# A change to a kernel

A Trainium2 kernel in raw Bass. Each change is traced through the code before it is run; then its result is given, and at the end why.

## The inputs

From the reference program:

~~~python
D_MODEL = 2048
BATCH = 1
SEQ = 256
DEPTH = 2
DEC_BATCH = 8
DEC_SEQ = 8
PAST_LEN = 2048
PAGE_SIZE = 128
MIX_WIDTH = D_MODEL
SB_HEAD_DIM = 64
SB_WIDTH = MIX_WIDTH // 4
SB_HEADS = SB_WIDTH // SB_HEAD_DIM
SB_BLOCK = 128
SB_BIAS_NEAR = -4.0
SB_BIAS_FAR = -10.0
SSD_HEAD_DIM = 64
SSD_WIDTH = MIX_WIDTH // 2
SSD_HEADS = SSD_WIDTH // SSD_HEAD_DIM
SSD_GROUPS = 2
SSD_STATE = 128
SSD_CONV = 4
SSD_CHUNK = 128
SSD_CONV_DIM = SSD_WIDTH + 2 * SSD_GROUPS * SSD_STATE
POOL_WIDTH = MIX_WIDTH - SB_WIDTH - SSD_WIDTH
POOL_WINDOWS = (2, 4, 8, 16)
POOL_GROUPS = len(POOL_WINDOWS)
POOL_GROUP_DIM = POOL_WIDTH // POOL_GROUPS
POOL_HIST = max(POOL_WINDOWS) - 1
D_FF = ((8 * D_MODEL // 3 + 255) // 256) * 256
FFN_CONV = 3
RMS_EPS = 1e-6
SPLITS = (SB_WIDTH, 2 * SB_WIDTH, 3 * SB_WIDTH,
          3 * SB_WIDTH + SSD_WIDTH,
          3 * SB_WIDTH + SSD_WIDTH + SSD_CONV_DIM,
          3 * SB_WIDTH + SSD_WIDTH + SSD_CONV_DIM + SSD_HEADS)
~~~

The reference program's inputs, by name, type and shape:

~~~text
x_prompt: float32 [1, 256, 2048]
x_sample: float32 [8, 8, 2048]
cache_k: float32 [2, 160, 128, 8, 64]
cache_v: float32 [2, 160, 128, 8, 64]
page_table: int32 [8, 16]
state_ssm: float32 [2, 8, 16, 64, 128]
state_ssm_conv: float32 [2, 8, 3, 1536]
state_pool: float32 [2, 8, 15, 512]
state_ffn_conv: float32 [2, 8, 2, 5632]
norm1: float32 [2, 2048]
w_in: float32 [2, 2048, 4624]
sb_bias: float32 [2, 8]
ssd_conv_w: float32 [2, 4, 1536]
ssd_conv_b: float32 [2, 1536]
dt_bias: float32 [2, 16]
a_log: float32 [2, 16]
d_skip: float32 [2, 16]
ssd_norm: float32 [2, 1024]
pool_w: float32 [2, 4, 128, 128]
pool_scale: float32 [2, 512]
w_out: float32 [2, 2048, 2048]
norm2: float32 [2, 2048]
w_gate: float32 [2, 2048, 5632]
w_up: float32 [2, 2048, 5632]
ffn_conv_w: float32 [2, 3, 5632]
ffn_conv_b: float32 [2, 5632]
w_down: float32 [2, 5632, 2048]
final_norm: float32 [2048]
~~~

## The kernel

This version passes the check below. Parts that the changes do not touch are left out, as marked.

~~~python
import concourse.bass as bass
from concourse import mybir
from collections import namedtuple
from contextlib import ExitStack
from itertools import count
F32 = mybir.dt.float32
F32R = mybir.dt.float32r
I32 = mybir.dt.int32
ALU = mybir.AluOpType
ACT = mybir.ActivationFunctionType
AX = mybir.AxisListType
ds = bass.ds
P = 128
D = 2048
DEPTH = 2
SEQ = 256
NB = 8
NT = 8
PAST = 2048
PAGE = 128
PAGES = PAST // PAGE
SAMP = NB * NT
TOK = SEQ + SAMP
KT = D // P
SBW = 512
SBH = 8
SBT = SBW // P
DH = 64
SSW = 1024
SSH = 16
SST = SSW // P
NG = 2
NS = 128
CVD = SSW + 2 * NG * NS
CVT = CVD // P
CVK = 4
POOLW = 512
PLT = POOLW // P
WINS = (2, 4, 8, 16)
PH = 15
FF = 5632
FT = FF // P
FK = 3
EPS = 1e-6
DTC = 3 * SBW + SSW + CVD
XPC = DTC + SSH
ZC = 3 * SBW
XBC = ZC + SSW
NEG = -1.0e30
PARTS = (16, 16, 12)
B_QKV, B_XBC, B_Z, B_XP, B_OUT = 0, 3, 6, 8, 9
B_PART = []
_b = 13
for _t in PARTS:
    B_PART.append((_b, _b + _t // 2))
    _b += _t // 2 + 4
BODIES = _b
PAIRS = NB // 2
CHUNKS = 4 * PAIRS
CPAGES = 4
RING = 8
GROUPS = 2 * CHUNKS
M_IN, M_MIX = 1, 2
MEETS = 2
TAILS = 32 + 2 * 64 + 32
MIX = {0: ("b", 0), 1: ("x", 0, 0), 2: ("x", 0, 1), 3: ("cum", 0), 4: ("dec",), 5: ("ctail", 0),
       6: ("c", 0, 0), 7: ("c", 0, 1), 8: ("c", 0, 2), 9: ("c", 0, 3), 10: ("ctail", 1), 11: ("y", 0, 0),
       12: ("ctail", 2), 13: ("y", 0, 1), 14: ("ptail", 0), 15: ("y", 0, 2), 16: ("ptail", 1), 17: ("y", 0, 3),
       19: ("s", 0), 20: ("s", 1), 21: ("s", 2), 22: ("s", 3),
       23: ("b", 1), 24: ("x", 1, 0), 25: ("x", 1, 1), 26: ("cum", 1), 27: ("pool", 0), 28: ("pool", 1), 29: ("pool", 2),
       30: ("c", 1, 0), 31: ("c", 1, 1), 32: ("c", 1, 2), 33: ("c", 1, 3), 34: ("n", 0),
       35: ("y", 1, 0), 36: ("n", 1), 37: ("y", 1, 1), 38: ("y", 1, 2), 39: ("pool", 3), 40: ("y", 1, 3),
# ... lines 73 to 84 stand in the diff
USE = {step: (i % 2, i // 2) for i, (slot, step) in enumerate(sorted(MIX.items()))}
USES = tuple(sum(b == bank for b, _ in USE.values()) for bank in range(2))
C_N1, C_N2, C_CW, C_CB, C_SN, C_PS = 0, 16, 32, 80, 92, 100
C_FW, C_FB, NPAR = 104, 236, 280
K_ID, K_GE, K_LE, K_ONE, K_NEG, K_SLE, K_SONE, K_SNEG, K_CNT, K_SEQ, K_HEAD, K_TOK, NCON = (
    0, 128, 256, 384, 512, 896, 960, 1024, 1088, 1152, 1160, 1162, 1194)
Views = namedtuple("Views", "hh hl qkv q k v z v_tok hbuf za prow plrow crow k_tok rn an kT wz lq zn rz wq o_rows y y_lo"
                            " y_hi out0 xw s_seq snew seg cs csS cbm ptailP bm sel p1 p2 pdiff fh fl")
def build(nc, a, o):
    with ExitStack() as ctx:
        at = [16512]
        def sb_at(name, shape, dt, offset):
            return nc.alloc_sbuf_tensor_at(name, shape, dt, offset=offset)
        def size(shape):
            n = 4
            for s in shape[1:]:
                n *= s
            return n
        def sb(name, shape, dt=F32):
            off = at[0]
            at[0] += (size(shape) + 31) // 32 * 32
            return sb_at(name, shape, dt, off)
        def sem(name):
            return ctx.enter_context(nc.semaphore(name))
        x = sb("x", [P, KT, TOK])
        hh_at = at[0]
        hh = sb("hh", [P, KT, TOK], F32R)
        hl_at = at[0]
        hl = sb("hl", [P, KT, TOK], F32R)
        ah_at = at[0]
        ah = sb("ah", [P, KT, TOK], F32R)
        al_at = at[0]
        al = sb("al", [P, KT, TOK], F32R)
        raw_at = at[0]
        raw = sb("raw", [P, 4, 8, 256])
        w_at = at[0]
        wh = sb("wh", [P, 2, 8, 256], F32R)
        wl = sb("wl", [P, 2, 8, 256], F32R)
        con = sb("con", [P, NCON])
        tok_m = sb("tok_m", [P, SBT, 2, NT])
        neg_m = sb("neg_m", [P, PAIRS * SAMP])
        head_m = sb("head_m", [P, 2])
        hot_m = sb("hot_m", [P, SBH])
        eights = sb("eights", [P, 2, 16])
        places = sb("places", [P, 4, NT])
        par = sb("par", [P, NPAR])
        hbias = sb("hbias", [P, SBH])
        hot = sb("hot", [P, SBH])
        hb = sb("hb", [P, 1])
        dskip = sb("dskip", [P, SST])
        skips = sb("skips", [P, SSH])
        dtb = sb("dtb", [SSH, 2])
        cend = sb("cend", [SSH, 10])
        ext_at = at[0]
        ext = sb("ext", [P, 2, SEQ + CVK - 1 + NB * (NT + CVK - 1)])
        rstd = sb("rstd", [P, TOK])
        hist_at = at[0]
        hist_c = sb("hist_c", [P, CVT, 24])
        tail_c = sb("tail_c", [P, CVT, 27])
        wdt_at = at[0]
        wdt_raw = sb("wdt_raw", [P, KT, SSH])
        wdt_hi = sb("wdt_hi", [P, KT, SSH], F32R)
        wdt_lo = sb("wdt_lo", [P, KT, SSH], F32R)
        dtT = sb("dtT", [SSH, 2, TOK])
        pages = sb("pages", [1, NB * PAGES], I32)
        xc_at = at[0]
        xc = sb("xc", [P, CVT, TOK])
        xp_at = at[0]
        XPL = SEQ + PH + NB * (NT + PH)
        xp = sb("xp", [P, PLT, XPL])
        assert at[0] <= nc.sbuf_usable_end, at[0]
        wnT = sb_at("wnT", [SAMP, PAIRS, P], F32, wdt_at)
        sn = sb_at("sn", [P, PAIRS * SAMP], F32, wdt_at + 2048)
        sp = sb_at("sp", [P, 2, 384], F32, wdt_at)
        kT1 = sb_at("kT1", [P, SBT, 512], F32, w_at + 16384)
        kring = sb_at("kring", [P, RING, SBW], F32, raw_at)
        sq2 = [sb_at("sq0", [P, 512], F32, raw_at + 16384), sb_at("sq1", [P, 512], F32, raw_at + 18432)]
        qp = sb_at("qp", [P, PAIRS, 2, SBT, 32], F32, raw_at + 20480)
        vring = sb_at("vring", [P, RING, SBW], F32, w_at)
        xtok = sb_at("xtok", [P, SSW + NG * NS], F32, raw_at + 24576)
# ... lines 165 to 314 left out
            for dst, src in (
                (prow[0:16, 0, :], wrow("norm1", l, "(t p) -> t p")),
                (prow[16:32, 0, :], wrow("norm2", l, "(t p) -> t p")),
                (prow[32:80, 0, :], wrow("ssd_conv_w", l, "k (t p) -> (k t) p")),
                (prow[80:92, 0, :], wrow("ssd_conv_b", l, "(t p) -> t p")),
                (prow[92:100, 0, :], wrow("ssd_norm", l, "(t p) -> t p")),
                (prow[100:104, 0, :], wrow("pool_scale", l, "(t p) -> t p")),
                (prow[0:88, 1, :], wrow("ffn_conv_w", l, "k (t p) -> (k t) p")[0:88, :]),
                (prow[0:44, 2, :], wrow("ffn_conv_w", l, "k (t p) -> (k t) p")[88:132, :]),
                (prow[44:88, 2, :], wrow("ffn_conv_b", l, "(t p) -> t p")),
            ):
                eng.dma_start(dst, src).then_inc(par_loaded, 16)
            eng.dma_start(wdt_raw[:], a["w_in"].rearrange("l (k p) n -> l p k n", p=P)[l, :, :, DTC:DTC + SSH]
                          ).then_inc(wdt_loaded, 16)
        def written(eng, l, *step):
            b, n = USE[step]
            eng.wait_ge(mix_mm[b], l * USES[b] + (n + 1))
        def read(eng, l, *step):
            b, n = USE[step]
            eng.wait_ge(mix_read[b], l * USES[b] + (n + 1))
        def tokens(blk):
            return (blk * P, P) if blk < 2 else (SEQ, SAMP)
        def wrow(name, l, rows):
            return a[name][l].rearrange(rows, p=P)
        @block.sync
        def _(sync):
            def unit(l, body, s, w, row, rows, col):
                sync.wait_ge(lo_done, (l * BODIES + body) * 8 + (2 * s + 2))
                alone(sync)
                sync.dma_start(raw[:, s, 0:rows, :],
                               w.rearrange("l (k p) n -> l p k n", p=P)[l, :, row:row + rows, ds(col, 256)]
                               ).then_inc(raw_loaded[s], 16)
            def body(l, b, w, row, rows, col0, col1, w1=None):
                for s in range(4):
                    unit(l, b, s, w if s < 2 or w1 is None else w1, row + (s % 2) * rows, rows,
                         col0 if s < 2 else col1)
            def x_in(h):
                cols = slice(h * (D // 2), (h + 1) * (D // 2))
                for c in range(2):
                    sync.dma_start(xin[c][h][:], a["x_prompt"][0, c * P:(c + 1) * P, cols]).then_inc(x_loaded[h], 16)
                sync.dma_start(xin[2][h][0:SAMP, :], a["x_sample"].rearrange("b t d -> (b t) d")[:, cols]
                               ).then_inc(x_loaded[h], 16)
            for l in range(DEPTH):
                s_seq = views[l].s_seq
                if l == 0:
                    x_in(0)
                    for s in range(4):
                        unit(l, B_QKV, s, a["w_in"], 8 * (s % 2), 8, 256 * (s // 2))
                        if s == 0:
                            x_in(1)
                    sync.dma_start(pages[:], a["page_table"].rearrange("b p -> (b p)").unsqueeze(0)
                                   ).then_inc(pages_loaded, 16)
                    sync.wait_ge(pages_loaded, 16)
                with sync.Fori(0 if l else 1, 3) as i:
                    body(l, i + B_QKV, a["w_in"], 0, 8, i * 512, i * 512 + 256)
                with sync.Fori(0, 3) as i:
                    body(l, i + B_XBC, a["w_in"], 0, 8, i * 512 + XBC, i * 512 + (XBC + 256))
                with sync.Fori(0, 2) as i:
                    body(l, i + B_Z, a["w_in"], 0, 8, i * 512 + ZC, i * 512 + (ZC + 256))
                body(l, B_XP, a["w_in"], 0, 8, XPC, XPC + 256)
                def state_in(i):
                    if i == 0:
                        written(sync, l, "y", 1, 3)
                    elif i < 4:
                        read(sync, l, "y", 2, 3)
                    else:
                        sync.wait_ge(s_stored[i % 4], l * 32 + 16)
                    sync.dma_start(s_seq[i % 4][:], a["state_ssm"][l, i].rearrange("(j e) p n -> (e p) j n", e=2)
                                   ).then_inc(s_loaded[i % 4], 16)
                for q in range(CHUNKS):
                    for k in range(RING):
                        slot = RING * (q - 1) + k
                        if q == 0:
                            sync.wait_ge(lo_done, (l * BODIES + B_XP + 1) * 8 + 2 * (k // 4) + 2)
                        else:
                            sync.wait_ge(k_T, l * (CHUNKS * 8) + (slot + 1))
                        at_page = (q // 4 * 2 + k // 4) * PAGES + 4 * (3 - q % 4) + k % 4
                        page = sync.value_load(pages[0:1, at_page:at_page + 1], min_val=0,
                                               max_val=a["cache_k"].shape[1] - 1)
                        sync.dma_start(kring[:, k, :], a["cache_k"][l, page].rearrange("s h d -> s (h d)")
# ... lines 395 to 402 stand in the diff
                                state_in(i)
                def out_unit(s, i):
                    unit(l, B_OUT if i is None else i + B_OUT, s, a["w_out"], 8 - 8 * (s % 2), 8,
                         (0 if i is None else i * 512) + 256 * (s // 2))
                def first_out(s):
                    unit(l, B_OUT, s, a["w_out"], (8, 8, 0, 0)[s], 8, 256 * (s % 2))
                sync.wait_ge(k_T, l * (CHUNKS * 8) + CHUNKS * 8 - 4)
                first_out(0)
                sync.wait_ge(k_T, l * (CHUNKS * 8) + CHUNKS * 8)
                first_out(1)
                sync.wait_ge(q_mm, l * GROUPS + GROUPS)
                sync.wait_ge(q_arg, l * CHUNKS + CHUNKS)
                first_out(2)
                for eng in ("pe", "dve", "pool"):
                    sync.wait_ge(at_stage[eng], stage(l, M_MIX))
                first_out(3)
                with sync.Fori(1, 4) as i:
                    for s in range(4):
                        out_unit(s, i)
                t0 = 0
                for part, tiles in enumerate(PARTS):
                    up, down = B_PART[part]
                    with sync.Fori(0, tiles // 2) as i:
                        body(l, i + up, a["w_gate"], 0, 8, i * 256 + t0 * P, i * 256 + t0 * P, a["w_up"])
                    if part == 2 and l + 1 < DEPTH:
                        body_done(sync, l, B_PART[1][1] + 3)
                        params_in(sync, l + 1)
                    with sync.Fori(0, 4) as i:
                        body(l, i + down, a["w_down"], t0, tiles // 2, i * 512, i * 512 + 256)
                    t0 += tiles
            for n in range(6):
                c, h = n // 2, n % 2
                T, cols = tokens(c)[1], slice(h * (D // 2), (h + 1) * (D // 2))
                sync.wait_ge(scaled_out[("dve", "act")[h]], c + 1)
                dst = o["y_prompt"][0, c * P:(c + 1) * P, :] if c < 2 else o["y_sample"].rearrange("b t d -> (b t) d")
                sync.dma_start(dst[:, cols], xout[0:T, c, cols]).then_inc(last_stored, 16)
            sync.wait_ge(last_stored, 6 * 16)
        @block.gpsimd
        def _(pool):
            pool.dma_start(con[:, 0:K_NEG], a["con"][:, 0:K_NEG]).then_inc(ident_loaded, 16)
            pool.dma_start(con[:, K_NEG:], a["con"][:, K_NEG:]).then_inc(con_loaded, 16)
            steps = count(1)
            def settled():
                pool.wait_ge(pool_step, next(steps))
            def square(buf, g, last=KT // 2 - 1):
                two = x[:, 2 * g:2 * g + 2, :]
                mm = pool.tensor_tensor(buf[:, 2:4, :] if g else buf[:, 0:2, :], two, two, ALU.mult)
                if g:
                    pool.drain()
                    mm = pool.tensor_tensor(buf[:, 0:2, :], buf[:, 0:2, :], buf[:, 2:4, :], ALU.add)
                    pool.drain()
                if g == last:
                    mm.then_inc(squares, 1)
            def histories_in(l):
                for dst, src in (
                    (views[l].crow[0][:], a["state_ssm_conv"][l].rearrange("b k c -> (b k) c")[:, 0:CVD // 2]),
                    (views[l].crow[1][:], a["state_ssm_conv"][l].rearrange("b k c -> (b k) c")[:, CVD // 2:]),
                    (views[l].plrow[:], a["state_pool"][l].rearrange("b k c -> (b k) c")),
                    (hbias[:], a["sb_bias"][l].unsqueeze(0).broadcast_to([P, SBH])),
                    (skips[:], a["d_skip"][l].unsqueeze(0).broadcast_to([P, SSH])),
                    (dtb[:, 0:1], a["dt_bias"][l].unsqueeze(1)),
                    (dtb[:, 1:2], a["a_log"][l].unsqueeze(1)),
                ):
                    pool.dma_start(dst, src).then_inc(rows_loaded, 16)
            histories_in(0)
            pool.wait_ge(pages_loaded, 16)
            pool.wait_ge(con_loaded, 16)
            for l in range(DEPTH):
                (hh, hl, sb_qkv, q, k, v, z, v_tok, hbuf, za, prow, plrow, crow, k_tok, rn, an, kT, wz, lq, zn, rz, wq, o_rows,
                 y, y_lo, y_hi, out0, xw, s_seq, snew, seg, cs, csS, cbm, ptailP, bm, sel, p1, p2, pdiff, fh, fl) = views[l]
                meet(pool, "pool", stage(l, M_IN))
                pool.dma_start(sel[:], a["sel"]).then_inc(sel_loaded, 16)
                pool.wait_ge(k_tok_out, l * 3 + 3)
                pool.wait_ge(v_tok_out, l * 3 + 3)
                for name, src in (("k", k_tok), ("v", v_tok)):
                    pool.dma_start(o[f"new_{name}_prompt"][l, 0].rearrange("(c p) h d -> p c (h d)", p=P),
                                   src[:, 0:2, :]).then_inc(kv_stored, 16)
                    pool.dma_start(o[f"new_{name}_sample"][l].rearrange("b t h d -> (b t) (h d)"),
                                   src[0:SAMP, 2, :]).then_inc(kv_stored, 16)
                def value_in(q, k):
# ... lines 483 to 545 left out
                def state_rows(i):
                    if i >= 2:
                        written(pool, l, "N", i - 2, 1)
# ... lines 549 to 552 left out
                def state_out(i):
                    read(pool, l, "N", i, 0)
                    read(pool, l, "N", i, 1)
# ... lines 556 to 561 left out
                for qn in range(CHUNKS + 3):
                    for k in range(8):
# ... lines 564 to 575 left out
                        for blk in range(3):
                            if slot == SLOT["cum", blk] + 2:
                                weighted_x(blk)
                        if slot == SLOT["ctail", 2] + 1:
                            conv_tails_out()
                        if slot == SLOT["ptail", 1] + 1:
                            pool_tails_out()
                        for blk in range(2):
                            if slot == SLOT["y", blk, 3] + 1:
                                gate(blk)
                        if slot == SLOT["n", 1] + 1:
# ... lines 587 to 590 left out
                        for i in range(NB):
                            if slot == SLOT["N", i, 1] + 1:
                                state_out(i)
                            if slot == SLOT["T", i, 1] + 1:
# ... lines 595 to 631 left out
        def _(act):
# ... lines 633 to 711 left out
            for l in range(DEPTH):
# ... lines 713 to 794 left out
                def step(s):
                    if s not in MIX:
                        return
                    kind, *at = MIX[s]
                    b, bank = USE[MIX[s]][0], ps[MIX_BANKS[USE[MIX[s]][0]]]
                    if kind == "s":
                        h = at[0]
                        written(act, l, *MIX[s])
# ... lines 803 to 806 left out
                    elif kind == "pool":
                        written(act, l, *MIX[s])
                        act.activation(hh[:, SBT + SST + at[0], :], bank[:, 0:TOK], ACT.Copy,
                                       scale=par[:, C_PS + at[0]:C_PS + at[0] + 1]).then_inc(p_hi, 1)
                    elif kind == "T":
                        i, h = at
                        written(act, l, *MIX[s])
                        if i >= 2 and h == 0:
                            written(act, l, "Y", i - 2)
# ... lines 816 to 834 left out
                def norm_y(s):
                    if s == SLOT["sum", 1] + 1:
                        act.wait_ge(y_ms, l + 1)
                        act.activation(rstd[:], rstd[:], ACT.Sqrt).then_inc(y_root, 1)
                    t = s - (SLOT["sum", 1] + 4)
# ... lines 840 to 842 left out
                def out_high(s):
                    act.wait_ge(raw_loaded[s], (l * BODIES + B_OUT + 1) * 16)
                    if s == 0:
                        written(act, l, "N", 7, 1)
# ... lines 847 to 855 left out
                for qn in range(CHUNKS + 3):
                    for k in range(8):
# ... lines 858 to 873 left out
                        if MIX.get(8 * qn + k - 1, ("",))[0] == "c":
                            exponentials(*MIX[8 * qn + k - 1][1:])
                        for blk in range(3):
                            if 8 * qn + k == SLOT["cum", blk] + 1:
# ... lines 878 to 933 left out
        def _(pe):
# ... lines 935 to 1017 left out
            for l in range(DEPTH):
# ... lines 1019 to 1186 left out
                def step(s):
                    if s not in MIX:
                        return
                    kind, *at = MIX[s]
                    b, n = USE[MIX[s]]
# ... lines 1192 to 1277 left out
                    elif kind == "Y":
# ... lines 1279 to 1285 left out
                    elif kind == "N":
# ... lines 1287 to 1294 left out
                    elif kind == "sum":
# ... lines 1296 to 1386 left out
        def _(dve):
# ... lines 1388 to 1557 left out
            for l in range(DEPTH):
# ... lines 1559 to 1736 left out
                def step(s):
                    if s not in MIX:
                        return
                    kind, *at = MIX[s]
                    b, bank = USE[MIX[s]][0], ps[MIX_BANKS[USE[MIX[s]][0]]]
                    if kind in ("s", "T"):
                        return
                    written(dve, l, *MIX[s])
# ... lines 1745 to 1757 left out
                    elif kind == "b":
                        dve.tensor_copy(xtok[0:T, SSW:], bank[0:T, 0:256])
                        dve.tensor_copy(tk[0:T, 0:2, :], bank[0:T, 256:288].rearrange("p (i h) -> p i h", i=2)
                                        ).then_inc(mix_read[b], 1)
                        dve.drain()
                    elif kind == "x":
                        j = at[1]
                        dve.tensor_tensor(xtok[0:T, 512 * j:512 * j + 512].rearrange("p (h d) -> p h d", h=8),
                                          bank[0:T, :].rearrange("p (h d) -> p h d", h=8),
                                          tk[0:T, 0, 8 * j:8 * j + 8].unsqueeze(2).broadcast_to([T, 8, DH]), ALU.mult
                                          ).then_inc(mix_read[b], 1)
                    elif kind == "cum":
                        dve.tensor_scalar(tk[0:T, 2, :], bank[0:T, 0:16], -1.0, None, ALU.mult)
                        dve.tensor_copy(tk[0:T, 4, :], bank[0:T, 0:16])
                        dve.drain()
                        dve.tensor_tensor(tk[0:T, 3, :], bank[0:T, 16:32], tk[0:T, 2, :], ALU.add)
                        le = tri_le if blk < 2 else con[0:T, K_SLE:K_SLE + T]
                        dve.tensor_tensor(cbm[0:T, :, 0:T], bank[0:T, P:P + 2 * T].rearrange("p (g t) -> p g t", g=2),
                                          le.unsqueeze(1).broadcast_to([T, NG, T]), ALU.mult).then_inc(mix_read[b], 1)
                    elif kind == "y":
                        j = at[1]
                        for i in range(2):
                            mm = dve.scalar_tensor_tensor(y[:, 2 * j + i, cols], xc[:, 2 * j + i, cols],
                                                          dskip[:, 2 * j + i:2 * j + i + 1],
                                                          bank[:, i * T:(i + 1) * T], ALU.mult, ALU.add)
                        mm.then_inc(mix_read[b], 1)
                    elif kind == "n":
                        h = at[0]
                        for j in range(4 * h, 4 * h + 4):
                            mm = dve.scalar_tensor_tensor(snew[:, j, :], snat[:, j, :], dec[:, j, 1:2],
                                                          bank[:, (j % 4) * NS:(j % 4 + 1) * NS], ALU.mult, ALU.add)
                        mm.then_inc(mix_read[b], 1)
                    elif kind == "ctail":
                        dve.tensor_copy(ctail[:, 512 * at[0]:512 * at[0] + 512], bank[0:27, :]).then_inc(mix_read[b], 1)
                    elif kind == "ptail":
                        rows = (PH, NB * PH)[at[0]]
                        dve.tensor_copy((ptailP, ptail)[at[0]][0:rows, :], bank[0:rows, :]).then_inc(mix_read[b], 1)
                    elif kind == "dec":
                        dve.tensor_copy(dec[:], bank[:, 0:80].rearrange("p (j c) -> p j c", j=SST)
                                        ).then_inc(mix_read[b], 1)
                    elif kind == "pool":
                        g = at[0]
                        dve.wait_ge(p_hi, l * PLT + g + 1)
                        dve.scalar_tensor_tensor(pool_lo[:, g, :], bank[:, 0:TOK], par[:, C_PS + g:C_PS + g + 1],
                                                 hh[:, SBT + SST + g, :].bitcast(F32), ALU.mult, ALU.subtract
                                                 ).then_inc(mix_read[b], 1)
                    elif kind == "Y":
                        i = at[0]
                        v5 = bank[:, 0:128].rearrange("p (j e t) -> p j e t", j=SST, e=2)
                        for e in range(2):
                            r = slice(DH * e, DH * e + DH)
                            dst = y[r, :, SEQ + i * NT:SEQ + (i + 1) * NT]
                            mm = dve.tensor_tensor(dst, dst, v5[r, :, e, :], ALU.add)
                        mm.then_inc(mix_read[b], 1)
                    elif kind == "N":
                        i, h = at
                        dst = s_seq[i % 4][:, 4 * h:4 * h + 4, :]
                        if h == 0:
                            dve.wait_ge(s_decayed, l * NB + i + 1)
                        dve.tensor_tensor(dst, dst, bank[:].rearrange("p (j n) -> p j n", j=4), ALU.add
                                          ).then_inc(mix_read[b], 1)
                    elif kind == "sum":
                        cols = slice(0, SEQ) if at[0] == 0 else slice(SEQ, TOK)
                        mm = dve.tensor_scalar(rstd[:, cols], bank[:, cols], 1.0 / SSW, EPS, ALU.mult, ALU.add)
                        mm.then_inc(mix_read[b], 1)
                        if at[0] == 1:
                            dve.drain().then_inc(y_ms, 1)
                def head_weights(blk, j):
                    T, n = tokens(blk)[1], 4 * blk + j
                    dve.wait_ge(c_exp, l * 12 + n + 1)
                    mm = dve.scalar_tensor_tensor(seg[n % 4][0:T, :, 0:T], seg[n % 4][0:T, :, 0:T], 1.0,
                                                  cbm[0:T, j // 2, 0:T].unsqueeze(1).broadcast_to([T, 4, T]),
                                                  ALU.min, ALU.mult)
                    if blk:
                        read(dve, l, "c", blk, j)
                        t0 = tokens(blk)[0]
                        dst = cs[j][:] if blk == 1 else csS[:, 4 * j:4 * j + 4, :]
                        mm = dve.tensor_tensor(dst, dst, xc[:, SST + NG + j // 2, t0:t0 + T].unsqueeze(1).broadcast_to(
                            [P, 4, T]), ALU.mult)
                    mm.then_inc(c_w, 1)
# ... lines 1838 to 1843 stand in the diff
                        dve.drain()
                        dve.tensor_tensor(z[:, 0:4, cols], z[:, 0:4, cols], z[:, 4:8, cols], ALU.add).then_inc(y_sq_s, 1)
                    if s == SLOT["sum", 1] + 2:
                        dve.wait_ge(y_root, l + 1)
                        dve.reciprocal(rstd[:], rstd[:])
                        dve.drain()
                    t = s - (SLOT["sum", 1] + 3)
                    if 0 <= t < SST:
                        dve.scalar_tensor_tensor(y[:, t, :], y[:, t, :], par[:, C_SN + t:C_SN + t + 1], rstd[:],
                                                 ALU.mult, ALU.mult).then_inc(y_normed, 1)
                    t = s - (SLOT["sum", 1] + 5)
                    if 0 <= t < SST:
                        dve.wait_ge(y_high, l * SST + t + 1)
                        dve.tensor_tensor(y_lo[:, t, :], y[:, t, :], y_hi[:, t, :].bitcast(F32), ALU.subtract)
                def out_lo(s):
                    if s == 0:
                        written(dve, l, "N", 7, 1)
                        dve.wait_ge(s_decayed, l * NB + NB)
                    if s == 1:
                        dve.wait_ge(snew_stored, l * 16 + 16)
                    for h in range(2):
                        dve.wait_ge(hi_done, (l * BODIES + B_OUT) * 8 + (2 * s + h + 1))
                        dve.tensor_tensor(out0[s][1][:, 4 * h:4 * h + 4, :], raw[:, s, 4 * h:4 * h + 4, :],
                                          out0[s][0][:, 4 * h:4 * h + 4, :].bitcast(F32), ALU.subtract).then_inc(lo_done, 1)
                for qn in range(CHUNKS + 3):
                    for k in range(8):
                        slot = 8 * qn + k
                        for s, at_ in enumerate(((CHUNKS, 1), (CHUNKS, 6), (CHUNKS + 2, 7))):
                            if (qn, k) == at_:
                                out_lo(s)
                        if qn < CHUNKS and k % 2 == 0:
                            key_copy(qn, k + 1)
                        if slot == 0:
                            prompt_low()
                        if slot == 1:
                            new_arguments()
                        if slot == 4:
                            new_sums()
                        if slot == 5:
                            dve.memset(wz[:], 0.0)
                            dve.drain().then_inc(wz_zero, 1)
                        if slot == SLOT["y", 0, 0]:
                            dve.wait_ge(kv_stored, l * 64 + 64)
                        if k == 3 and 1 <= qn <= CHUNKS:
                            chunk_relu(qn - 1)
                        if k == 5 and 1 <= qn <= CHUNKS:
                            chunk_argument(qn - 1)
                        if k == 6 and qn >= 6 and qn % 4 == 2:
                            pair_low((qn - 6) // 4)
                        if k == 7 and qn >= 5 and qn % 4 == 1:
                            pair_mask((qn - 5) // 4)
                        if slot - 3 in MIX and MIX[slot - 3][0] == "c":
                            head_weights(*MIX[slot - 3][1:])
                        step(slot)
                        norm_y(slot)
                dve.memset(ext[:], 0.0)
                meet(dve, "dve", stage(l, M_MIX))
                def ffn_low(i, g):
                    for t in (4 * i + 2 * g, 4 * i + 2 * g + 1):
                        plane_low(l * 2 + 2, ffn_plane(fh, t), ffn_plane(fl, t), t, C_N2)
                def gate_history():
                    dve.wait_ge(frow_T, l + 1)
                    for part in range(4):
                        dve.tensor_copy(hist_f[:, 11 * part:11 * part + 11, :].rearrange("p c k -> p (c k)"),
                                        ps[4 + part][:, 0:11 * 16])
                    dve.drain()
                def first_sum(g):
                    body_steps(dve, l, B_OUT, 6 + 2 * g)
                    take_sum(0, g, ((ps[4], ps[5]), (ps[3], ps[7]))[g])
                out_lo(3)
                first_sum(0)
                sum_bodies(l, B_OUT, lambda: (first_sum(1), ffn_low(0, 0)), 8, ffn_low, scale=gate_history, first=1)
                lo(l, B_PART[0][0], 0)
                take(l, B_OUT, 3, 1, take_sum)
                lo(l, B_PART[0][0], 1)
                ffn_low(3, 0)
                ffn_low(3, 1)
                left, t0, done = None, 0, 0
                for part, tiles in enumerate(PARTS):
                    up, down = B_PART[part]
# ... lines 1924 to 2054 left out
~~~

## The check

Each version is built for the chip and then run in the instruction-level simulator with its race detector on. The run must end, and the outputs must be finite and agree with the reference within bounds. A version can fail by a data race, a semaphore race, a deadlock, NaN or inf, wrong values, a read of memory that it has not written, or a refusal by the build. The simulator fills memory that was never written with NaN and refuses most reads of bytes that still belong to an earlier tile. The race detector takes semaphore waits and drains, with what follows from them, as order. Queue order serves between TensorE's matmuls and transposes, except in the row-tile case below; on another engine it does not order a compute instruction's write after an earlier compute instruction's read, whatever the distance. It also counts as data races, when nothing orders them, two engines on one PSUM bank and 32-partition quadrant, reads included; two matmuls from different row tiles of one tiling mode into one bank and quadrant; and two Pool instructions in which different Q7 cores both read or both write the same 16 partitions, the cores being counted from each operand's start partition. A wait on an engine's compute instruction covers its earlier compute instructions. Most reads of SBUF or PSUM bytes last written under another tensor's name are refused, padding included.

## Change 1, to the kernel above

~~~diff
--- before.py
+++ after.py
@@ -73,12 +73,12 @@
        41: ("b", 2), 42: ("x", 2, 0), 43: ("x", 2, 1), 44: ("cum", 2),
        46: ("c", 2, 0), 47: ("c", 2, 1), 48: ("c", 2, 2), 49: ("c", 2, 3),
        51: ("y", 2, 0), 52: ("sum", 0), 53: ("y", 2, 1), 54: ("y", 2, 2), 55: ("T", 0, 0), 56: ("y", 2, 3),
-       57: ("T", 0, 1), 59: ("Y", 0), 60: ("N", 0, 0), 61: ("N", 0, 1), 65: ("T", 1, 0), 66: ("T", 1, 1)}
+       57: ("T", 0, 1), 59: ("Y", 0), 60: ("N", 0, 0), 61: ("N", 0, 1), 64: ("T", 1, 0), 66: ("T", 1, 1)}
 for _i in range(2, NB):
-    _s = 67 + 5 * (_i - 2)
+    _s = 70 + 6 * (_i - 2)
     MIX.update({_s: ("T", _i, 0), _s + 1: ("Y", _i - 1), _s + 2: ("T", _i, 1), _s + 3: ("N", _i - 1, 0),
                 _s + 4: ("N", _i - 1, 1)})
-MIX.update({98: ("Y", 7), 99: ("N", 7, 0), 100: ("N", 7, 1), 101: ("sum", 1)})
+MIX.update({107: ("Y", 7), 108: ("N", 7, 0), 109: ("N", 7, 1), 112: ("sum", 1)})
 SLOT = {step: slot for slot, step in MIX.items()}
 assert len(SLOT) == len(MIX)
 MIX_BANKS = (3, 7)
@@ -395,8 +395,8 @@
                                        ).then_inc(k_loaded[k], 16)
                         if slot == SLOT["y", 1, 3] + 2:
                             state_in(0)
-                        if slot == SLOT["y", 2, 3] + 3:
-                            for i in range(1, 4):
+                        for i in range(1, 4):
+                            if slot == SLOT["y", 2, 3] + 4 * i - 1:
                                 state_in(i)
                         for i in range(4, NB):
                             if slot == SLOT["N", i - 4, 1] + 3:
@@ -1838,6 +1838,7 @@
                 def norm_y(s):
                     cols = slice(SEQ, TOK)
                     if s == SLOT["Y", NB - 1] + 1:
+                        dve.drain()
                         dve.tensor_tensor(y[:, :, cols], y[:, :, cols], z[:, :, cols], ALU.mult)
                         dve.drain()
                         dve.tensor_tensor(z[:, :, cols], y[:, :, cols], y[:, :, cols], ALU.mult)
~~~

### Trace

1. Hunks in order.
 - MIX: ("T",1,0) moves from 65 to 64; the loop base and stride become 70 and 6; the tail steps move to 107, 108, 109 and 112. This touches SLOT, USE, banks 3 and 7, and `mix_mm`/`mix_read`.
 - Sync: `state_in(1..3)` are issued at three separate slots. This touches `s_seq[1..3]` and `s_loaded[1..3]`.
 - DVE `norm_y`: a `drain` is added before the product of `y` and `z`.

2. Do keys collide? i=2 gives T20 70, Y1 71, T21 72, N10 73, N11 74. i=4 gives 82 to 86. i=7 gives T70 100, Y6 101, T71 102, N60 103, N61 104. The tail is 107, 108, 109, 112. All keys are distinct.

3. Do the bank counts move? `USE` enumerates `sorted(MIX.items())`. The old sequence after 61 was T10, T11, T20, Y1, T21, N10, N11 and so on; the new one is the same. Every (bank, n) pair and `USES` are therefore unchanged, and `written` and `read` wait for the same values. Bank reuse is still two MIX steps apart.

4. Do steps fall outside the loops? They run to 8*(16+3)-1 = 151. The DVE `norm_y` scales rows at 115 to 122 and makes the low parts at 117 to 124; ACT starts at 116. `out_lo(0)` is at 8*16+1 = 129, after N71 at 109, and `state_out(7)` is at 110. Every step is emitted.

5. Sync loads: `SLOT["y", 2, 3] + 4 * i - 1` gives 59, 63, 67 for i = 1, 2, 3. `slot = RING * (q - 1) + k` reaches 119, so each is met once. For i≥4, N(i-4,1)+3 gives 64, 77, 83, 89, also in range.

6. The order on sync is now 1, 2, 4, 3. Can `state_in(4)` at 64 block the load of state 3 for ever? It waits `s_stored[0] >= l*32+16`, which the store of state 0 must meet; that store is called at Pool slot 62 and waits for N00 and N01. T30, the first MIX step on state 3, is at 76, and state 0's steps end at 61. Nothing printed for state 0 needs state 3. The kring loads at sync slot s serve slot s+8, so slots up to 71 are already supplied when sync stops at 64. No cycle appears.

7. Load before use: state 1 is issued at 59 and T10 is at 64; state 2 at 63 and 70; state 3 at 67 and 76; state 4 at 64 and 82; state 7 at 89 and 100. State 7 needs state 3's store, called at N31+1 = 87. Each load precedes its use by at least five slots and none depends on a later step. `read(sync, l, "y", 2, 3)` is kept in each call. The `s_loaded` waits in the consumers are left out.

8. Pool order: old state_out(0) 62, T11+1 67, T21+1 70, state_out(1) 72, T31+1 75. New: 62, 67, 73, 75, 79. The end is T71+1 103, state_out(6) 105, state_out(7) 110. The sequence is preserved, so `state_rows` waiting for N(i-2,1) still follows it: T31+1 at 79 comes after N11 at 74. ACT's wait for Y(i-2) at T(i,0) also points backwards: 70 against 59, 100 against 95.

9. Is the DVE read of `y` after Y7 ordered? Y7 moves from 98 to 107, and `norm_y` from 99 (k=3, where `chunk_relu` runs first) to 108 (k=4). At 108 the printed calls before it are `key_copy` and the N70 step. The Trainium skill says that queue order alone does not make a VectorE read after write safe. The new `dve.drain()` stands directly before `dve.tensor_tensor(y[:, :, cols], y[:, :, cols], z[:, :, cols], ALU.mult)`, so Y7's two adds are finished. This closes the dependency.

10. The following operations: drains separate `y*y` and the half sum, so the later write of `y` at 115 follows the read. The sum at 112 ends in `drain().then_inc(y_ms, 1)`; ACT's root at 113 waits for that; the reciprocal at 114 waits `y_root` and drains. The low part reads `y[:, t, :]` after `y_high`. Y0 at 59 is unmoved relative to the prompt `y` steps.

11. Do shared bytes become unsafe because `norm_y` ends at 124 rather than 113? `first_out(0)` waits for `k_T` at 124 and fills `raw[:, 0]`, over `kring`. The places of `y_lo`, `y_hi` and `s_seq` are in left-out lines, so that alias cannot be settled. `out_lo(0)` still waits for N71 and `s_decayed`.

12. Weighing: no count, slot or semaphore value goes wrong in the printed lines. The riskiest new access is the product of `y` and `z` at 108 straight after Y7, closed by the added drain. Hidden aliasing in the later norm slots is the remaining risk. The forecast is a pass.

Verdict before the run: it passes the check (chance of passing: 80 in 100).

### Result

The version passed the check. It also gave the right result on a Trainium2 chip.

## Why change 1 passed

A near version failed with a data race:

~~~text
RaceCondition: Single-core race (core 0)
READ(y_0_132) without proper synchronization with prior op WRITE(y_0_132) which is DVE instruction #609, but this READ is only synchronized with DVE instructions through #608.
Prior Instruction I-28984 : DVE TensorTensor wait:S[mix_mm0]>=46 out=[dt.float32@y_0_132_set+312:[[2560, 64], [320, 8], [1, 8]]] in=[dt.float32@y_0_132_set+312:[[2560, 64], [320, 8], [1, 8]], dt.float32@ps3_set:[[512, 64], [16, 8], [1, 8]]] op=AluOpType.add 
[cut]
~~~

From that version to this one:

~~~diff
--- before.py
+++ after.py
@@ -79,5 +79,5 @@
     MIX.update({_s: ("T", _i, 0), _s + 1: ("Y", _i - 1), _s + 2: ("T", _i, 1), _s + 3: ("N", _i - 1, 0),
                 _s + 4: ("N", _i - 1, 1)})
-MIX.update({107: ("Y", 7), 109: ("N", 7, 0), 110: ("N", 7, 1), 112: ("sum", 1)})
+MIX.update({107: ("Y", 7), 108: ("N", 7, 0), 109: ("N", 7, 1), 112: ("sum", 1)})
 SLOT = {step: slot for slot, step in MIX.items()}
 assert len(SLOT) == len(MIX)
@@ -1839,4 +1839,5 @@
                     cols = slice(SEQ, TOK)
                     if s == SLOT["Y", NB - 1] + 1:
+                        dve.drain()
                         dve.tensor_tensor(y[:, :, cols], y[:, :, cols], z[:, :, cols], ALU.mult)
                         dve.drain()
~~~

The weakest place is the first `y` by `z` product in `norm_y`, one slot after ("Y", 7). The `dve.drain()` now directly before it keeps it right.

The near version's message names `y_0_132` and a DVE add waiting on `mix_mm0`. The offset 312 is SEQ + 7·NT, the columns of i = 7. The write is therefore one of the two adds of ("Y", 7), the first: its output starts at partition 0, which is e = 0. The reader is cut from the message; the next read of these columns in the printed DVE code is the product at `SLOT["Y", NB - 1] + 1`, slot 108.

In that version ("N", 7, 0) stood at 109, so slot 108 had no MIX step and no printed drain before the product. The message says that the read was synchronized only through #608, not #609. This version moves N to 108 and adds the drain. The drain alone covers both adds; whether the move would have sufficed is not run.

The rule comes from the message, and from the check, which takes semaphore waits and drains as order: DVE queue order alone did not order this read after the write. The Trainium skill's VectorE page measured stale reads on the chip between two consecutive ops with no semaphore; there one intervening op also removed them.

In the passing kernel the product stood at slot 99, after `chunk_relu` (k = 3) and the N step. Likely an unseen wait or drain in `chunk_relu` protected it.

The trace in hindsight. The forecast was right. Step 9 decided it: the product at 108 follows Y7 at 107, and the drain closes it.

Step 6, "slots up to 71 are already supplied", is true but one short: the load at sync slot 64 is issued before `state_in(4)`, so by its own s+8 rule it is 72. That rule rests on left-out consumers.

Step 7, "is kept in each call": `elif i < 4` gives `read(sync, l, "y", 2, 3)` to states 1 to 3 only; states 4 to 7 wait `s_stored`.

The consumers' `s_loaded` waits and the aliases of step 11 rested on left-out lines. The pass settles for the simulator the alias doubt and the sync order 1, 2, 4, 3; the chip run shows a right result only.

To carry over. When steps on an in-order VectorE queue are respaced, check each dependent read of the preceding step's output for its own drain or semaphore wait, since work that used to stand between them may have supplied the order.
